# Transformer layer: sparse attention, retention, and seven-product squared-ReLU feed-forward in float32

A Trainium2 kernel in Tile, and a series of changes to it. Each change is traced through the code, then its result is given.

The kernel projects the input, runs attention and retention, and leaves the residual stream in the `hac` tiles, with an unscaled copy in the DRAM tiles `dH`. In the projections and the feed-forward each float32 product is done as three TensorE matmuls over high and low parts, split off mostly by ScalarE and VectorE. The feed-forward uses seven products per 2 by 2 block, except in `up(0)`, which does the plain eight: sixteen `up` steps send their operands to `dU` or keep them in `kept`, and eight groups of two `down` steps accumulate into the `ys` tiles. `norm` leaves the mean square plus `EPS` in `r2[0]`; `residual` adds `h` times that factor, and the last group multiplies by its reciprocal. Tiles share slots by tag, PSUM tiles go round rings of banks, and tracked dependencies and slot releases order the engines.

## The inputs

The reference program's inputs, by name, type and shape:

~~~text
x: float32 [1, 1024, 1024]
ln1_w: float32 [1, 1024]
w_in: float32 [1, 1024, 2840]
q_norm_w: float32 [1, 64]
k_norm_w: float32 [1, 3, 64]
cmp_pe_k: float32 [1, 32, 64]
cmp_pe_v: float32 [1, 32, 64]
cmp_wk1: float32 [1, 2048, 256]
cmp_wk2: float32 [1, 256, 64]
cmp_wv1: float32 [1, 2048, 256]
cmp_wv2: float32 [1, 256, 64]
ret_norm_w: float32 [1, 4, 128]
w_out: float32 [1, 1024, 1024]
ln2_w: float32 [1, 1024]
w_up: float32 [1, 1024, 4096]
w_down: float32 [1, 4096, 1024]
~~~

## The kernel

This version passes the check below. Parts that the changes do not touch are left out, as marked.

~~~python
import itertools
import math
from contextlib import ExitStack, nullcontext
import numpy as np
import concourse.bass as bass
import concourse.tile as tile
from concourse import mybir
from concourse._compat import with_exitstack
F32 = mybir.dt.float32
F32R = mybir.dt.float32r
I32 = mybir.dt.int32
AF = mybir.ActivationFunctionType
ALU = mybir.AluOpType
AX = mybir.AxisListType
PSUM = bass.MemoryType.PSUM
DRAM = bass.MemoryType.DRAM
S = 1024
D = 1024
NK = 8
NH = 8
NT = 8
FF = 4096
EPS = 1e-6
BIG = 1.0e30
WBUF, RBUF, XBUF, VBUF, PBUF, TBUF = 6, 2, 6, 2, 5, 4
SB, WOR, RL, RT = 3, 2, 5, 3
CR, RR, RR2, RATE = 0.5, 0.7, 1.0, [0.85, 0.6, 0.45, 0.4, 0.5, 0.6, 0.55, 0.4, 1.0]
BANKS = {"A1": [0, 1, 2, 3, 4], "M1": [5, 6], "C1": [7], "S2": [5, 6, 7], "T2": [0, 1, 2], "O2": [3], "A2": [4],
         "S3": [5, 6], "M3": [0, 1, 2], "A3": [4, 7, 3], "A4": [4, 7, 3, 5, 6, 2], "R4": [0, 1], "UX": [0, 1, 2], "UY": [3, 4, 7], "UZ": [5, 6], "DX": [2, 0, 1], "DY": [3, 4], "DZ": [5, 6, 7]}
PIECES = ["C", "KW", "Q0", "Q1", "RQ", "RK", "RVA", "RVB", "RG0", "RG1"]
TAB = {"C": 0, "KW": 1, "Q0": 1, "Q1": 1, "RQ": 2, "RK": 3}
WCOL = {"C": 16, "KW": 18, "Q0": 20, "Q1": 20}
RETW = 22
NVEC = 26
def weave(main, side, ratio):
    due = 0.0
    for _ in main:
        due += ratio
        while due >= 1.0:
            due -= 1.0
            if next(side, "end") == "end":
                due = -1e9
    for _ in side:
        pass
def blend(a, b, side, ratio):
    due = 0.0
    while True:
        x, y = next(a, "end"), next(b, "end")
        if x == "end" and y == "end":
            return
        due += ratio
        while due >= 1.0:
            due -= 1.0
            next(side, None)
def alternate(a, b):
    while True:
        x, y = next(a, "end"), next(b, "end")
        if x == "end" and y == "end":
            return
        yield
def staggered(gens):
    old = iter(())
    for g in gens:
        for step in g:
            yield
            if step == "tail":
                break
            next(old, None)
        yield from old
        old = g
    yield from old
def chain(*gens):
    for g in gens:
        yield from g
@with_exitstack
def hybrid_layer(ctx, tc, xT, x, wfm, wv, vecs, pe, w1, w2, w_out, w_up, w_down,
                 ident_d, bones_d, tabs, cmask_d, cau_d, win_d, tri_d, rowm_d, selc_d, out):
    nc = tc.nc
    dram = ctx.enter_context(tc.tile_pool(name="dram", bufs=1, space=DRAM))
    top = ctx.enter_context(tc.tile_pool(name="top", bufs=1))
    cst = ctx.enter_context(tc.tile_pool(name="cst", side="right", bufs=1))
    anchor = []
    def paced():
        return tc.issue_after(anchor[0]) if anchor else nullcontext()
    banks = ctx.enter_context(tc.tile_pool(name="banks", reuse_waits="tile", bufs=1, space=PSUM))
    class Ring:
        def widen(self):
            self.banks = itertools.cycle(BANKS["A2"] + BANKS["S2"][:2])
        def __init__(self, name):
            self.banks = itertools.cycle(BANKS[name])
        def tile(self, shape, dtype, name, tag=None):
            return banks.tile(shape, dtype, name=name, tag=f"bank{next(self.banks)}")
    def const(name, src, shape, pool):
        t = pool.tile(shape, F32, name=name)
        nc.gpsimd.dma_start(t, src)
        return t
    vec = top.tile([128, NVEC], F32, name="vec")
    nc.sync.dma_start(vec, vecs)
    ones = top.tile([128, 128], F32, name="ones")
    nc.vector.memset(ones, 1.0)
    dC = dram.tile([128, 2, 2, S + 64], F32R, name="dC")
    dK = dram.tile([128, 2, 2, S], F32R, name="dK")
    dQ = [dram.tile([128, 2, 2, S], F32R, name=f"dQ{g}") for g in range(2)]
    dRQ = dram.tile([128, 2, 2, S], F32R, name="dRQ")
    dRK = dram.tile([128, 2, 2, S], F32R, name="dRK")
    dRV = [dram.tile([NT, 128, 2, 2, 128], F32R, name=f"dRV{j}") for j in range(2)]
    dRG = [dram.tile([NT, 128, 2, 128], F32, name=f"dRG{j}") for j in range(2)]
    dV = dram.tile([NT, 128, 4, 2, 64], F32R, name="dV")
    dH = [dram.tile([128, S], F32, name=f"dH{o}") for o in range(NK)]
    dU = [[dram.tile([128, 2, 512], F32R, name=f"dU{p}{n}") for n in range(7)] for p in range(16)]
    dMix = [dram.tile([128, 2, S], F32R, name=f"dMix{j}") for j in range(4)]
    r1 = cst.tile([128, NT + 56], F32, name="r1")[:, :NT]
    r1sq = cst.tile([128, NT], F32, name="r1sq")
    nr1 = cst.tile([128, NT], F32, name="nr1")
    r1sq64 = cst.tile([128, NT], F32, name="r1sq64")
    gates = cst.tile([128, NT, 24], F32, name="gates")
    kcy = cst.tile([128, 2, 2, 64], F32R, name="kcy")
    vcs = [cst.tile([128, 2, 2, 64], F32R, name=f"vcs{g}") for g in range(2)]
    def head(d, h, part):
        return d[32 * h:32 * h + 32, part]
    def move(dst, src, q=None):
        return (q or nc.sync).dma_start(dst.bitcast(F32), src.bitcast(F32)).ins
    def fetch(tile, d, h, ts, swap=0):
        for part in range(2):
            at = 64 * (part ^ swap)
            move(tile[at:at + 64], head(d, h, part)[:, :, ts])
    def sub_lo(lo, src, hi, eng=nc.vector):
        eng.tensor_tensor(lo, src, hi.bitcast(F32), op=ALU.subtract)
    def rsqrt(pool, v, shape, tag):
        y = pool.tile(shape, F32, name=tag + "_y", tag=tag + "_y")
        a = pool.tile(shape, F32, name=tag + "_a", tag=tag + "_a")
        nc.vector.tensor_scalar(y.bitcast(I32), v.bitcast(I32), scalar1=-0.5, scalar2=1597463007.0,
                                op0=ALU.mult, op1=ALU.add)
        for n in range(3):
            nc.vector.tensor_tensor(a, y, y, op=ALU.mult)
            nc.vector.scalar_tensor_tensor(a, a, -0.5, v, op0=ALU.mult, op1=ALU.mult)
            nc.vector.scalar_tensor_tensor(v if n == 2 else y, a, 1.5, y, op0=ALU.add, op1=ALU.mult)
    st = ExitStack()
    xp = st.enter_context(tc.tile_pool(name="xp", reuse_waits="tile", bufs=1))
    wp = st.enter_context(tc.tile_pool(name="wp", reuse_waits="tile", bufs=WBUF))
    stage = ExitStack()
    sb = stage.enter_context(tc.tile_pool(name="sb", reuse_waits="tile", bufs=2))
    xhi = [xp.tile([128, S], F32R, name=f"xhi{k}") for k in range(NK)]
    xlo = [xp.tile([128, S], F32R, name=f"xlo{k}") for k in range(NK)]
# ... lines 145 to 147 left out
    def ahead():
        if len(chunks) < len(order):
            key = order[len(chunks)]
            chunks[key] = load_chunk(*key)
    def load_chunk(name, c):
# ... lines 153 to 155 left out
        raw = wp.tile([128, 560], F32, name=f"wr_{name}{c}", tag="wraw", bufs=RBUF)
        hi = wp.tile([128, 560], F32R, name=f"wh_{name}{c}", tag="whi")
        lo = wp.tile([128, 560], F32R, name=f"wl_{name}{c}", tag="wlo")
# ... lines 159 to 162 left out
    def prep_x(k):
        raw = xr.tile([128, S], F32, name=f"xraw{k}", tag="raw")
        for h in range(2):
            ts = slice(512 * h, 512 * h + 512)
            nc.sync.dma_start(raw[:, ts], xT[k][:, ts])
            nc.scalar.activation(xhi[k][:, ts], raw[:, ts], AF.Copy, scale=vec[:, k:k + 1])
            nc.vector.scalar_tensor_tensor(xlo[k][:, ts], raw[:, ts], vec[:, k:k + 1], xhi[k][:, ts].bitcast(F32),
                                           op0=ALU.mult, op1=ALU.subtract)
        return raw
    def add_squares(k, raw, acc):
        sq = acc if k == 0 else xr.tile([128, S], F32, name=f"xsq{k}", tag="xsq", bufs=2)
        nc.scalar.activation(sq, raw, AF.Square)
        if k:
            nc.vector.tensor_tensor(acc, acc, sq, op=ALU.add)
    def stats(acc):
        ssum = pms.tile([128, NT], F32, name="ssum", tag="pt")
        for t in range(NT):
            nc.tensor.matmul(ssum[:, t:t + 1], acc[:, 128 * t:128 * t + 128], ones[:, 0:1], start=True, stop=True)
        nc.vector.tensor_scalar(r1, ssum, scalar1=1.0 / D, scalar2=EPS, op0=ALU.mult, op1=ALU.add)
        rsqrt(cst, r1, [128, NT], "r1n")
        nc.vector.tensor_tensor(r1sq, r1, r1, op=ALU.mult)
        nc.vector.tensor_scalar(nr1, r1, scalar1=-1.0, scalar2=None, op0=ALU.mult)
        nc.vector.tensor_scalar(r1sq64, r1sq, scalar1=1.0 / 64, scalar2=None, op0=ALU.mult)
    def mm3(ps, name, t, k, half):
        wh, wl = (w[:, k % 4] for w in chunks[name, 2 * t + k // 4])
        ts = slice(half * 512, half * 512 + 512)
        nc.tensor.matmul(ps, wh, xhi[k][:, ts], start=k == 0, stop=False)
        nc.tensor.matmul(ps, wh, xlo[k][:, ts], start=False, stop=False)
        nc.tensor.matmul(ps, wl, xhi[k][:, ts], start=False, stop=k == NK - 1)
    tables = {}
    def load_tables(name):
        if name in TAB:
            for half in range(2):
                if (TAB[name], half) not in tables:
                    tab = tables[TAB[name], half] = sb.tile([128, 2, 512], F32, name=f"tab_{name}{half}", tag="tab")
                    nc.sync.dma_start(tab, tabs[TAB[name], half])
    def drain_rope(name, half, pA, pB):
# ... lines 200 to 203 left out
        t1 = sb.tile([128, 512], F32, name=f"t1_{name}{half}", tag="t1")
        t2 = sb.tile([128, 512], F32, name=f"t2_{name}{half}", tag="t2", bufs=1)
        t3 = sb.tile([128, 512], F32, name=f"t3_{name}{half}", tag="t3")
        t4 = sb.tile([128, 512], F32, name=f"t4_{name}{half}", tag="t4", bufs=1)
        if name in WCOL:
            raw = sb.tile([128, 2, 512], F32, name=f"raw_{name}{half}", tag="raw")
            sq = sb.tile([128, 2, 512], F32, name=f"sq_{name}{half}", tag="sq", bufs=1)
# ... lines 211 to 213 left out
            ss = pms.tile([128, 4, 4], F32, name=f"ss_{name}{half}", tag="pt")
# ... lines 215 to 217 left out
            s = sb.tile([128, 4, 4], F32, name=f"s_{name}{half}", tag="s")
# ... lines 219 to 227 left out
            sw = sb.tile([128, 16, 32], F32, name=f"sw_{name}{half}", tag="sw", bufs=1)
            nc.vector.tensor_copy(sw, s.rearrange("p t h -> p (t h)")[:, :, None].broadcast_to([128, 16, 32]))
            bc = pms.tile([128, 512], F32, name=f"bc_{name}{half}", tag="pt")
# ... lines 231 to 245 left out
        for j, o in ((0, t1), (1, t3)):
            stg = sb.tile([128, 2, 512], F32R, name=f"stg_{name}{half}{j}", tag="stg", bufs=SB)
# ... lines 248 to 250 left out
    def fm_piece(name, pp=None):
        load_tables(name)
        pp = pp or {}
        for t in range(2):
            for h in range(2):
                if (t, h) in pp:
                    continue
                p = pp[t, h] = pacc.tile([128, 512], F32, name=f"a_{name}{t}{h}", tag="acc")
# ... lines 259 to 267 left out
    def tm_piece(name):
        n = 280 if name == "V" else 256
        for t in range(NT):
            p = pacc.tile([128, 512], F32, name=f"a_{name}{t}", tag="acc")
# ... lines 272 to 282 left out
            if name[:2] == "RG":
                g = wp.tile([128, 2, 128], F32, name=f"g{name}{t}", tag="vs", bufs=VBUF)
# ... lines 285 to 288 left out
            stg = wp.tile([128, 512], F32R, name=f"vs{name}{t}", tag="vs", bufs=VBUF)
# ... lines 290 to 309 left out
    def compress():
        for g in range(2):
            nc.vector.memset(vcs[g].bitcast(F32), 0.0)
        w2r = cp.tile([128, 2, 2, 64], F32, name="w2r", bufs=1)
        nc.sync.dma_start(w2r, w2)
        w2h = cp.tile([128, 2, 2, 2, 64], F32R, name="w2h", bufs=1)
        w2l = cp.tile([128, 2, 2, 2, 64], F32R, name="w2l", bufs=1)
# ... lines 317 to 324 left out
        for kv in range(2):
            ext = cp.tile([128, 2, 2, S + 64], F32R, name=f"ext{kv}", tag="ext", bufs=1)
# ... lines 327 to 331 left out
            hid = cp.tile([128, 2, 2, 2, 64], F32R, name=f"hid{kv}", tag="hid", bufs=1)
            for hf in range(2):
                ps = pcp.tile([128, 2, 2, 66], F32, name=f"cps{kv}{hf}", tag="pt")
                for i in range(16):
                    if i % 4 == 0:
                        raw = cp.tile([128, 4, 128], F32, name=f"w1r{kv}{hf}{i}", tag="w1r", bufs=3)
# ... lines 338 to 341 left out
                        wh = cp.tile([128, 4, 128], F32R, name=f"w1h{kv}{hf}{i}", tag="w1h", bufs=3)
                        wl = cp.tile([128, 4, 128], F32R, name=f"w1l{kv}{hf}{i}", tag="w1l", bufs=3)
# ... lines 344 to 350 left out
                lo = cp.tile([128, 2, 66], F32, name=f"clo{kv}{hf}", tag="clo")
                pre = cp.tile([128, 2, 66], F32, name=f"cpre{kv}{hf}", tag="cpre")
                nc.scalar.copy(lo, ps[:, 1])
                nc.vector.tensor_tensor(pre, ps[:, 0], lo, op=ALU.add)
                act = cp.tile([128, 2, 64], F32, name=f"cact{kv}{hf}", tag="cact")
# ... lines 356 to 359 left out
            if kv == 0:
                ps = pcp.tile([128, 2, 64], F32, name="kcps", tag="pt")
# ... lines 362 to 366 left out
                both = cp.tile([128, 2, 64], F32R, name="kcb", bufs=1)
# ... lines 368 to 372 left out
            else:
                for g in range(2):
                    ps = pcp.tile([128, 64], F32, name=f"vcps{g}", tag="pt")
# ... lines 376 to 385 left out
    def retention(h, hf):
        half = slice(512 * hf, 512 * hf + 512)
        ry = rp.tile([128, 512], F32R, name=f"ry{h}{hf}", tag="ry", bufs=RL)
        rq = rp.tile([128, 512], F32R, name=f"rq{h}{hf}", tag="rq", bufs=RL)
        ryp = rp.tile([128, 512], F32R, name=f"ryp{h}{hf}", tag="ryp", bufs=RL)
        rv = rp.tile([128, 4, 2, 128], F32R, name=f"rv{h}{hf}", tag="rv", bufs=RL)
        rg = rp.tile([128, 4, 128], F32, name=f"rg{h}{hf}", tag="rg", bufs=RL)
# ... lines 393 to 400 left out
        if hf == 0:
            totals[h] = rp.tile([128, 128], F32, name=f"tot{h}", bufs=1)
        total = totals[h]
        yn = rp.tile([128, 4, 128], F32, name=f"yn{h}{hf}", tag="yn")
        for i in range(2):
            c, t0 = 2 * hf + i, 256 * i
            ps = psc.tile([128, 384], F32, name=f"ri{h}{c}", tag="s")
# ... lines 408 to 412 left out
            ih = rp.tile([128, 384], F32R, name=f"ih{h}{c}", tag="ih")
            il = rp.tile([128, 384], F32R, name=f"il{h}{c}", tag="il")
# ... lines 415 to 418 left out
            if c:
                sh = rp.tile([128, 2, 128], F32R, name=f"sh{h}{c}", tag="sh")
                nc.scalar.copy(sh[:, 0], total)
                sub_lo(sh[:, 1], total, sh[:, 0], nc.gpsimd)
            if c < 3:
                kd = rp.tile([128, 2, 2, 2, 64], F32R, name=f"kd{h}{c}", tag="kd")
                pt = pms.tile([128, 2, 128], F32, name=f"kp{h}{c}", tag="pt")
# ... lines 426 to 430 left out
            yc = pacc.tile([128, 2, 2, 128], F32, name=f"py{h}{c}", tag="acc")
# ... lines 432 to 442 left out
            if c < 3:
                state = pacc.tile([128, 512], F32, name=f"st{h}{c}", tag="acc")[:, :256]
# ... lines 445 to 455 left out
        bn = rp.tile([128, 4, 6], F32, name=f"bn{h}{hf}", tag="bn")
        mv = rp.tile([128, 4, 2], F32, name=f"mv{h}{hf}", tag="mv")
        v = rp.tile([128, 4], F32, name=f"vv{h}{hf}", tag="vv")
# ... lines 459 to 465 left out
        nb = rp.tile([128, 4], F32, name=f"nb{h}{hf}", tag="nb")
# ... lines 467 to 472 left out
        pb = pms.tile([128, 512], F32, name=f"rb{h}{hf}", tag="pt")
        for t in range(4):
            nc.tensor.transpose(pb[:, 128 * t:128 * t + 128], yn[:, t], ident)
        m2 = mixr[h, hf] = (mb if hf else ma).tile([128, 2, 512], F32R, name=f"mixr{h}{hf}", tag=f"m{h}")
# ... lines 477 to 480 left out
    def piece(name):
        return tm_piece(name) if name in ("V", "RVA", "RVB", "RG0", "RG1") else fm_piece(name)
    with ExitStack() as s1:
# ... lines 484 to 487 left out
        ps = {f: pacc.tile([128, 512], F32, name="a_%s%d%d" % f, tag="acc") for f in first}
        with tc.tile_pool(name="xr", side="right", reuse_waits="tile", bufs=XBUF) as xr:
            acc = xr.tile([128, S], F32, name="xacc", bufs=1)
# ... lines 491 to 509 left out
        pet = sb.tile([64, 2, 64], F32, name="pet", tag="t2", bufs=1)
        for kv in range(2):
            nc.sync.dma_start(pet[:, kv], pe[kv].rearrange("(j i) l -> i j l", j=2))
        peh = sb.tile([64, 2, 2, 64], F32R, name="peh", tag="t4", bufs=1)
# ... lines 514 to 518 left out
        with tc.tile_pool(name="cp", reuse_waits="tile", bufs=2) as cp:
# ... lines 520 to 522 left out
        ak = late.enter_context(tc.tile_pool(name="ak", side="right", reuse_waits="tile", bufs=3))
        ae = late.enter_context(tc.tile_pool(name="ae", side="right", reuse_waits="tile", bufs=1))
        def load_k(g, half):
            out = []
            ts = slice(512 * half, 512 * half + 512)
            for br in range(2):
                y = ak.tile([128, 512], F32R, name=f"y{br}{g}{half}", tag=f"y{br}")
                yp = ak.tile([128, 512], F32R, name=f"yp{br}{g}{half}", tag=f"yp{br}")
                fetch(y, dK, 2 * br + g, ts)
                fetch(yp, dK, 2 * br + g, ts, 1)
                out.append((y, yp))
            return out
        def load_v(g, half):
            v = ae.tile([128, 4, 2, 128], F32R, name=f"v{g}{half}", tag="v", bufs=3)
            for br in range(2):
                move(v[:, :, br], dV[4 * half:4 * half + 4, :, 2 * br + g].rearrange("t p a d -> p t (a d)"))
            return v
        def load_q(g, J):
            q = ae.tile([128, 4, 256], F32R, name=f"q{g}{J}", tag="q", bufs=2)
            for h in range(4):
                fetch(q[:, h], dQ[g], h, slice(256 * J, 256 * J + 256))
            return q
# ... lines 545 to 562 left out
    def attention(other):
        pcm, biases = {}, {}
        def compressed(g, J, q):
            bias = biases[g, J] = ap.tile([128, 2, 16], F32, name=f"sbias{g}{J}", tag="sbias")
            for u in range(2):
                t = 2 * J + u
                ps = psc.tile([128, 4, 2, 64], F32, name=f"sc{g}{t}", tag="s")
# ... lines 570 to 573 left out
                full = pcm[g, t] = ap.tile([128, 4, 64], F32, name=f"pcm{g}{t}", tag="pcm", bufs=4)
# ... lines 575 to 577 left out
                sm = ap.tile([128, 4, 4], F32, name=f"sm{g}{t}", tag="sm")
# ... lines 579 to 591 left out
                else:
                    nc.gpsimd.tensor_tensor(p, p, sm[:, 2, :, None].broadcast_to([128, 4, n]), op=ALU.mult)
                    yield
                    acc = ap.tile([128, 64], F32, name=f"pa{g}{t}", tag="pa", bufs=1)
                    sl = ap.tile([128, 16], F32, name=f"sl{g}{t}", tag="sl", bufs=1)
                    best = ap.tile([128, 8], F32, name=f"top{g}{t}", tag="top")
# ... lines 598 to 608 left out
        def scored(ps, qt, ks, c0, c1):
            for half in range(2):
                a, b = max(c0, 512 * half), min(c1, 512 * half + 512)
                if a < b:
                    for j in range(2):
                        nc.tensor.matmul(ps[:, a - c0:b - c0], qt, ks[half][j][:, a - 512 * half:b - 512 * half],
                                         start=j == 0, stop=j == 1)
        def scores(g, J, r, q, res):
            h = 4 * g + r
            ks, kw = ([keys.get((g, half), (None, None))[br] for half in range(2)] for br in range(2))
            sm = ap.tile([128, 3, 2, 2], F32, name=f"rs{J}{h}", tag="rs", bufs=4)
            mn = ap.tile([128, 2, 3], F32, name=f"mn{J}{h}", tag="mn", bufs=4)
            for u in range(2):
                t = 2 * J + u
                qt = q[:, r, u * 128:u * 128 + 128]
                buf = ap.tile([128, 1408], F32, name=f"p{J}{h}{u}", tag="p", bufs=PBUF)
                n = 128 * (t + 1)
                step = 0
                for col in range(0, n, 512):
                    w = min(512, n - col)
                    ps = psc.tile([128, 512], F32, name=f"ss{t}{h}{col}", tag="s")
# ... lines 630 to 654 left out
                ps = psc.tile([128, 512], F32, name=f"sw{t}{h}", tag="s")
# ... lines 656 to 671 left out
        def split_T(pt, w, nm):
            th = ap.tile([128, 512], F32R, name=f"th{nm}", tag="th", bufs=TBUF)
            tl = ap.tile([128, 512], F32R, name=f"tl{nm}", tag="tl", bufs=TBUF)
            nc.scalar.copy(th[:, :w], pt[:, :w])
            sub_lo(tl[:, :w], pt[:, :w], th[:, :w])
            return th, tl
        def cmp_T(g, J, rp_):
            pt = ppt.tile([128, 512], F32, name=f"ct{g}{J}{rp_}", tag="pt")
            for u in range(2):
                nc.tensor.transpose(pt[:, 128 * u:128 * u + 128],
                                    pcm[g, 2 * J + u][:, 2 * rp_:2 * rp_ + 2].rearrange("p a c -> p (a c)"), ident)
            ch = ap.tile([128, 256], F32R, name=f"ch{g}{J}{rp_}", tag="ch", bufs=1)
            cl = ap.tile([128, 256], F32R, name=f"cl{g}{J}{rp_}", tag="cl", bufs=1)
            nc.scalar.copy(ch, pt[:, :256])
            sub_lo(cl, pt[:, :256], ch)
            return ch, cl
        box = {}
        def values(g, J, r, res):
# ... lines 690 to 707 left out
            po = pov.tile([128, 256], F32, name=f"po{J}{h}", tag="o")
            todo = []
            def product():
                bank, parts, last = todo.pop(0)
                for n, (o, (kt, br, us, cols)) in enumerate(bank):
                    cs = slice(128 * us[0], 128 * us[-1] + 128)
                    end = last and n == len(bank) - 1
                    for q in parts:
                        mm = nc.tensor.matmul(po[:, cs], vals[g, kt // 4][:, kt % 4, br], q[:, o:o + 128 * len(us)],
                                              start=False, stop=end and q is parts[1])
                anchor[:] = [mm.ins]
            for i, bank in enumerate(banks):
                pt = ppt.tile([128, 512], F32, name=f"pt{J}{h}{i}", tag="pt")
# ... lines 721 to 736 left out
        def finish(J, h, po):
            hp, e = divmod(h, 2)
            if e == 0:
                box["m"] = ap.tile([128, 256], F32, name=f"mh{J}{hp}", tag="mh", bufs=1)
                box["t"] = ap.tile([128, 256], F32, name=f"mt{J}{hp}", tag="mt", bufs=1)
# ... lines 742 to 745 left out
            if e:
                m2 = ap.tile([128, 2, 256], F32R, name=f"m2{J}{hp}", tag="m2", bufs=1)
# ... lines 748 to 777 left out
    def load_wout(o, part, eng):
        raw = op.tile([128, 4, 128], F32, name=f"wor{o}{part}", tag="wor", bufs=WOR)
        nc.sync.dma_start(raw, w_out[o][:, 4 * part:4 * part + 4])
        wh = op.tile([128, 4, 128], F32R, name=f"woh{o}{part}", tag=f"woh{o}")
        wl = op.tile([128, 4, 128], F32R, name=f"wol{o}{part}", tag=f"wol{o}")
        nc.scalar.copy(wh, raw)
        sub_lo(wl, raw, wh, eng)
        wo[o, part] = wh, wl
    def load_mix(pool, hf):
        for k in range(4):
            m = mixa[k, hf] = pool.tile([128, 2, 512], F32R, name=f"mixa{k}{hf}", tag=f"m{k}")
            move(m, dMix[k][:, :, 512 * hf:512 * hf + 512])
    def product(p, o, part, mix, hf, ks=range(4)):
        wh, wl = wo[o, part]
        for k in ks:
            mh, ml = mix[k, hf][:, 0], mix[k, hf][:, 1]
            with paced():
                nc.tensor.matmul(p, wh[:, k], mh, start=k == ks[0], stop=False)
                nc.tensor.matmul(p, wh[:, k], ml, start=False, stop=False)
                nc.tensor.matmul(p, wl[:, k], mh, start=False, stop=k == ks[-1])
            yield
    def rows_a(hf):
        ts = slice(512 * hf, 512 * hf + 512)
        load_mix(mb if hf else ma, hf)
        for o in range(NK):
            p = pacc.tile([128, 512], F32, name=f"oa{o}{hf}", tag="acc")
# ... lines 804 to 809 left out
    def rows_r(hf, ks=range(4), then=None, order=range(NK)):
        ts = slice(512 * hf, 512 * hf + 512)
        for o in order:
            p = pacc.tile([128, 512], F32, name=f"ob{o}{hf}{ks[0]}", tag="acc")
            yield from product(p, o, 1, mixr, hf, ks)
            nc.vector.tensor_tensor(hac[o][:, ts], p, hac[o][:, ts], op=ALU.add)
            if then:
                then(o, hf)
            yield
    def early():
        nonlocal op, ma, hs
        st.close()
        hs = ctx.enter_context(tc.tile_pool(name="hs", reuse_waits="tile", bufs=1))
        r2.append(hs.tile([128, S], F32, name="r2"))
        ma = ctx.enter_context(tc.tile_pool(name="ma", reuse_waits="tile", bufs=1))
        op = mxs.enter_context(tc.tile_pool(name="op", reuse_waits="tile", bufs=1))
        for o in range(NK):
            hac.append(hs.tile([128, S], F32, name=f"hac{o}", tag=f"hac{o}"))
# ... lines 828 to 834 left out
    with ExitStack() as s1:
        ap = s1.enter_context(tc.tile_pool(name="at", side="right", reuse_waits="tile", bufs=2))
# ... lines 837 to 842 left out
    mb = mxs.enter_context(tc.tile_pool(name="mb", reuse_waits="tile", bufs=1))
    with ExitStack() as s1:
        rp = s1.enter_context(tc.tile_pool(name="rp", side="right", reuse_waits="tile", bufs=RT))
# ... lines 846 to 850 left out
    NU, NG = 16, 8
    raws = ctx.enter_context(tc.tile_pool(name="raws", side="right", reuse_waits="tile", bufs=3))
    ups = ExitStack()
    hp_ = ups.enter_context(tc.tile_pool(name="hp", side="right", reuse_waits="tile", bufs=1))
    fw = ups.enter_context(tc.tile_pool(name="fw", side="right", reuse_waits="tile", bufs=1))
    hhi = {n: [hp_.tile([128, 512], F32R, name=f"bh{n}{m}") for m in range(4)] for n in ("11", "21", "T2")}
    hlo = {"T2": [hp_.tile([128, 512], F32R, name=f"blT2{m}") for m in range(4)]}
    mas = [ma.tile([128, 2, 512], F32R, name=f"bl{k}", tag=f"m{k}") for k in range(4)]
    for i, n in enumerate(("11", "21")):
        hlo[n] = [t[:, i] for t in mas]
    def split(to, raw):
        nc.scalar.copy(to[0], raw)
        sub_lo(to[1], raw, to[0])
    def minus(out, a, b, op=ALU.subtract):
        nc.vector.tensor_tensor(out, a, b, op=op)
    def quarter(half, m, hf):
        return hac[4 * half + m][:, 512 * hf:512 * hf + 512]
    def raw_tile(nm):
        return raws.tile([128, S], F32, name=nm, tag="raw")
    def scaled(o, hf):
        ts = slice(512 * hf, 512 * hf + 512)
        nc.gpsimd.dma_start(dH[o][:, ts], hac[o][:, ts])
        nc.scalar.activation(hac[o][:, ts], hac[o][:, ts], AF.Copy, scale=vec[:, 8 + o:9 + o])
    def part(n, m):
        return hhi[n][m], hlo[n][m]
    def early_sums(m):
        t2 = fw.tile([128, 512], F32, name=f"t2{m}", tag="s", bufs=2)
        minus(quarter(0, m, 0), quarter(0, m, 1), quarter(0, m, 0))
        minus(t2, quarter(1, m, 1), quarter(0, m, 0))
        split(part("T2", m), t2)
        minus(quarter(1, m, 0), quarter(1, m, 0), t2)
    def late_sums():
        for m in range(4):
            split(part("T1", m), quarter(0, m, 0))
        for m in range(4):
            minus(quarter(0, m, 1), quarter(1, m, 1), quarter(0, m, 1))
            split(part("T3", m), quarter(0, m, 1))
        for m in range(4):
            split(part("T4", m), quarter(1, m, 0))
# ... lines 890 to 894 left out
    def spot(name, shape=(128, 2, 512), dtype=F32R):
        pool, tag = next(spots)
        return places[pool].tile(list(shape), dtype, name=name, tag=tag)
    def operand(p, n):
        i = next(slots[max(0, p - NU + 3)])
        pool, tag = (hs, f"hac{i}") if i < 8 else (fw, f"wo{i}")
        t = pool.tile([128, 2, 512], F32R, name=f"w{n}_{p}", tag=tag)
        return t[:, 0], t[:, 1]
    wu, wr = {}, {}
    def fetch_up(p):
        if p < NU:
            wr[p] = [raw_tile(f"raw{p}{i}") for i in range(2)]
            for i, t in enumerate(wr[p]):
                nc.sync.dma_start(t, w_up[2 * p + i].rearrange("p k c -> p (k c)"))
    def blocks(p):
        return [t[:, 512 * j:512 * j + 512] for t in wr[p] for j in range(2)]
    def first_up(p):
        if p >= NU:
            return
        wu[p] = {}
        for n, t in zip(("11", "12") if p else ("11", "12", "21", "22"), blocks(p)):
            wu[p][n] = operand(p, n)
            split(wu[p][n], t)
    def sums_up(p):
        a1, a2, b1, b2 = blocks(p)
        s1 = fw.tile([128, 512], F32, name=f"s{p}", tag="s", bufs=2)
# ... lines 921 to 930 left out
    def up(p):
        w = wu[p]
        def product(ps, wn, hn, first):
            wh, wl = w[wn]
            for m in range(4):
                cs = slice(128 * m, 128 * m + 128)
                bh, bl = part(hn, m)
                nc.tensor.matmul(ps, wh[:, cs], bh, start=first and m == 0, stop=False, skip_group_check=not first)
                nc.tensor.matmul(ps, wh[:, cs], bl, start=False, stop=False, skip_group_check=not first)
                nc.tensor.matmul(ps, wl[:, cs], bh, start=False, stop=m == 3, skip_group_check=not first)
        def temp(nm):
            return fp.tile([128, 512], F32, name=f"{nm}{p}", tag="tmp", bufs=11)
        def relu2(out, src):
            nc.scalar.activation(out, src, AF.Relu)
            nc.scalar.activation(out, out, AF.Square)
        def keep(n, t):
            if p == NU - 1:
                kept[n] = spot(f"k{n}_{p}")
                split((kept[n][:, 0], kept[n][:, 1]), t)
                return
            to = hs.tile([128, 2, 512], F32R, name=f"k{n}_{p}", tag=f"hac{next(stages[p >= NU - 3])}")
            split((to[:, 0], to[:, 1]), t)
            move(dU[p][n], to, nc.gpsimd)
        def sums(u11, u12, u22):
            minus(u11, u12, u11)
            keep(3, u11)
            minus(u12, u22, u12)
            keep(4, u12)
            minus(u22, u22, u11)
            keep(2, u22)
        def last(u21, t2):
            keep(1, u21)
            minus(u21, u21, t2)
            keep(6, u21)
        if p == 0:
            us = []
            for hf, pair in ((0, ("11", "21")), (1, ("12", "22"))):
                for i, ring in enumerate((px, py_)):
                    ps = ring.tile([128, 512], F32, name=f"pp{hf}{i}")
# ... lines 970 to 979 left out
        x = px.tile([128, 512], F32, name=f"px{p}")
        z = pz.tile([128, 512], F32, name=f"pz{p}")
# ... lines 982 to 988 left out
        y = py_.tile([128, 512], F32, name=f"py{p}")
        product(x, "S2", "T2", False)
        u12 = temp("u12")
        nc.scalar.copy(u12, x)
        product(y, "S1", "T1", True)
        u22 = temp("u22")
        nc.scalar.copy(u22, y)
        yield
        product(x, "S3", "T3", False)
        nc.vector.tensor_tensor(u22, x, u22, op=ALU.add)
        relu2(u22, u22)
# ... lines 1000 to 1010 left out
    hr = ups.enter_context(tc.tile_pool(name="hr", side="right", reuse_waits="tile", bufs=1))
    def both(pool, n, tag):
        hhi[n] = [pool.tile([128, 512], F32R, name=f"bh{n}{m}", tag=f"h{tag}{m}") for m in range(4)]
        hlo[n] = [pool.tile([128, 512], F32R, name=f"bl{n}{m}", tag=f"l{tag}{m}") for m in range(4)]
    for n in ("12", "22"):
        both(hr, n, n)
    fetch_up(0)
    for o in range(NK):
        scaled(o, 0)
        split(part("21" if o >= 4 else "11", o % 4), quarter(o // 4, o % 4, 0))
    first_up(0)
    pacc = Ring("A4")
    def ready(o, hf):
        scaled(o, 1)
        split(part("22" if o >= 4 else "12", o % 4), quarter(o // 4, o % 4, 1))
# ... lines 1026 to 1028 left out
    fp = ctx.enter_context(tc.tile_pool(name="fp", reuse_waits="tile", bufs=2))
    hq = ups.enter_context(tc.tile_pool(name="hq", side="right", reuse_waits="tile", bufs=1))
    for n in ("T1", "T4"):
        both(hq, n, n)
    def norm():
        for o in range(NK):
            h = raw_tile(f"hs{o}")
            nc.sync.dma_start(h, dH[o])
            if o == 0:
                nc.scalar.activation(r2[0], h, AF.Square)
            else:
                nc.scalar.activation(h, h, AF.Square)
                nc.vector.tensor_tensor(r2[0], r2[0], h, op=ALU.add)
            yield
        for hf in range(2):
            r = r2[0][:, 512 * hf:512 * hf + 512]
            ps = pz.tile([128, 512], F32, name=f"pr{hf}")
            nc.tensor.matmul(ps, ones, r, start=True, stop=True)
            nc.vector.tensor_scalar(r, ps, scalar1=1.0 / D, scalar2=EPS, op0=ALU.mult, op1=ALU.add)
            yield
    plain = up(0)
    next(plain)
    fetch_up(1)
    first_up(1)
# ... lines 1053 to 1056 left out
    for _ in plain:
        pass
    pairs = [(0, NU - 1)] + [(2 * g - 1, 2 * g) for g in range(1, NG)]
    def load_w(g, c, parts, q=nc.gpsimd):
        cols = slice(256 * c, 256 * c + 256)
        for k, p in enumerate(pairs[g]):
            for i, to in enumerate(parts):
                q.dma_start(to(k), w_down[2 * p + i].rearrange("p (h n) -> p h n", h=2)[:, :, cols])
    def sums_w(b):
        minus(b[3], b[4], b[6], ALU.add)
        minus(b[2], b[3], b[0])
        minus(b[4], b[0], b[4])
        minus(b[5], b[1], b[2])
    def by_half(t):
        return t.rearrange("p (q n) -> p q n", q=2)
    def first_w():
        t = [fw.tile([128, 2, 2, 256], F32, name=f"wq0{i}", tag=f"wo{8 + i}") for i in range(4)]
        load_w(0, 0, [lambda q: t[0][:, :, q], lambda q: t[1][:, :, q]], nc.sync)
        b = {n: t[i][:, j].rearrange("p q n -> p (q n)")
             for i, ns in enumerate(((0, 4), (1, 6), (3, 2), (5,))) for j, n in enumerate(ns)}
        yield
        def put(n, i=None):
            if i is None:
                w0[n] = [fp.tile([128, 512], F32R, name=f"w0{n}{j}", tag="tmp", bufs=11) for j in range(2)]
            else:
                to = hs.tile([128, 2, 512], F32R, name=f"w0{n}", tag=f"hac{i}")
                w0[n] = [to[:, 0], to[:, 1]]
            split(w0[n], b[n])
        sums_w(b)
        for n in (0, 3, 5):
            put(n)
        yield
        put(2)
        put(4)
        put(1, 2)
        yield
        put(6, 3)
        yield
        yield
    sums, w0 = norm(), {}
    for p in range(1, NU):
        fetch_up(p + 1)
        ahead = first_w() if p == NU - 1 else itertools.repeat(None)
        next(ahead)
        sums_up(p)
        for _ in up(p):
            next(ahead)
        first_up(p + 1)
        if p >= 4:
            next(sums, None)
    ups.close()
    with ExitStack() as s1:
        fd = s1.enter_context(tc.tile_pool(name="fd", reuse_waits="tile", bufs=1))
        dx, dy, dz = Ring("DX"), Ring("DY"), Ring("DZ")
        def wide(n, g, c, dtype=F32R):
            return fd.tile([128, 7, 2, 256], dtype, name=f"{n}_{g}{c}", tag=n if n == "wq" else f"{n}{c}")
        parts_w = {(g, c): [wide(n, g, c) for n in ("wh", "wl")] for g, c in ((1, 0), (0, 1))}
        places["fd"], early, raw_w = fd, {}, {}
        for k in (10, 9, 8, 7, 0, 1, 2, 3, 4, 5, 6):
            if k == 8:
                raw_w[0, 1] = wide("wq", 0, 1, F32)
            early[k] = fd.tile([128, 2, 512], F32R, name=f"u{'0' if k < 7 else '1'}{k}", tag=f"u{k}")
        for _ in range(11):
            next(spots)
        early = [early[k] for k in range(11)]
        def later_w(g, c):
            wq = raw_w.pop((g, c), None) or wide("wq", g, c, F32)
            wh, wl = parts_w.pop((g, c), None) or [wide(n, g, c) for n in ("wh", "wl")]
            load_w(g, c, [lambda q: wq[:, 0:5:4, q], lambda q: wq[:, 1:7:5, q]])
            sums_w({n: wq[:, n] for n in range(7)})
            for part in (slice(0, 3), slice(3, 7)):
                split((wh[:, part], wl[:, part]), wq[:, part])
            return {n: (wh[:, n], wl[:, n]) for n in range(7)}
        def load_u(g, order):
            ops = {}
            for n in order:
                for q, p in enumerate(pairs[g]):
                    if (g, q) == (0, 1):
                        ops[n, q] = kept[n]
                        continue
                    ops[n, q] = early.pop(0) if early else spot(f"u{g}{n}{q}")
                    move(ops[n, q], dU[p][n])
            return ops
        def down(ps, ws, us, n, j, first):
            cs = slice(128 * j, 128 * j + 128)
            wh, wl = ws[n]
            for q in range(2):
                u = us[n, q]
                nc.tensor.matmul(ps, wh[:, q, cs], u[:, 0], start=first and q == 0, stop=False, skip_group_check=not first)
                nc.tensor.matmul(ps, wl[:, q, cs], u[:, 0], start=False, stop=False, skip_group_check=not first)
                nc.tensor.matmul(ps, wh[:, q, cs], u[:, 1], start=False, stop=q == 1, skip_group_check=not first)
        def add(g, ps, o, hf, first, last):
            ts = slice(512 * hf, 512 * hf + 512)
            y = ys[o][:, ts]
            if g == 0 and first:
                nc.scalar.copy(y, ps)
                return
            nc.vector.tensor_tensor(y, ps, y, op=ALU.add)
            if g == NG - 1 and last:
                nc.vector.tensor_tensor(y, y, inverse[hf], op=ALU.mult)
                nc.sync.dma_start(out[o][:, ts], y)
        def residual(h, o, hf):
            ts = slice(512 * hf, 512 * hf + 512)
            minus(h[:, ts], h[:, ts], r2[0][:, ts], ALU.mult)
            minus(ys[o][:, ts], ys[o][:, ts], h[:, ts], ALU.add)
        inverse, tiles, halves = [], iter(range(NK)), []
        ORDER = (0, 1, 2, 3, 4, 5, 6)
        ws = {n: [by_half(t) for t in w0[n]] for n in range(7)}
        us = load_u(0, (0, 3, 5, 2, 4, 1, 6))
        ys = [hs.tile([128, S], F32, name=f"y{o}", tag=f"hac{o}") for o in (0, 1, 4, 5, 2, 3, 6, 7)]
        ys = [ys[i] for i in (0, 1, 4, 5, 2, 3, 6, 7)]
        for g in range(NG):
            for c in range(2):
                nxt = later_w(g + c, 1 - c) if g + c < NG else None
                if c and g + 1 < NG:
                    nus = load_u(g + 1, ORDER)
                if (not c and 0 < g < NG - 1) or (g, c) in ((0, 1), (3, 1)):
                    o = next(tiles)
                    h = spot(f"h{o}", (128, S), F32)
                    nc.sync.dma_start(h, dH[o])
                    halves += [(h, o, 0), (h, o, 1)]
                due = {5: 1} if not c else {3: 1} if g not in (0, 3) else {1: 1, 3: 1, 5: 1}
                x, y, z = ([r.tile([128, 512], F32, name=f"{n}{g}{c}{j}") for j in range(2)]
                           for n, r in (("dx", dx), ("dy", dy), ("dz", dz)))
                for n in ORDER if g or c else (0, 3, 5, 2, 4, 1, 6):
                    ps = y if n in (3, 5) else z if n == 1 else x
                    for j in range(2):
# ... lines 1184 to 1186 left out
                        else:
                            k = 2 * c + j
                            to, hf, where = {1: (k, 0, "fl"), 2: (k, 1, "f"), 3: (k + 4, 1, "f"), 4: (k + 4, 1, "l"),
                                             5: (k, 1, "l"), 6: (k + 4, 0, "fl")}[n]
                            add(g, ps[j], to, hf, ("f" in where) if (g or c) else n in (1, 3, 5, 6), "l" in where)
                    if n in due and halves:
                        residual(*halves.pop(0))
                    if (g, c) == (0, 1) and n in (2, 6):
                        t = fp.tile([128, 512], F32, name=f"inv{n}", tag="tmp", bufs=11)
                        nc.vector.reciprocal(t, r2[0][:, 512 * len(inverse):512 * len(inverse) + 512])
                        inverse.append(t)
                ws = nxt
            us = nus
_NAMES = ["xT", "x", "wfm", "wv", "vecs", "pe", "w1", "w2", "w_out", "w_up", "w_down",
          "ident", "bones", "tabs", "cmask", "cau", "winm", "tri", "rowm", "selc"]
def _constants():
    f = np.float32
    t = np.arange(S)
    inv = (10000.0 ** (-np.arange(32, dtype=np.float64) / 32)).astype(f)
    ang = t.astype(f)[:, None] * inv[None, :]
    cos, sin = np.cos(ang).T, np.sin(ang).T
    tabs = np.empty((4, 128, 2, S), f)
    tabs[1, :, 0], tabs[1, :, 1] = np.tile(cos, (4, 1)), np.tile(sin, (4, 1))
# ... lines 1210 to 1238 left out
def _layout(x, ln1_w, w_in, q_norm_w, k_norm_w, cmp_pe_k, cmp_pe_v, cmp_wk1, cmp_wk2, cmp_wv1, cmp_wv2,
            ret_norm_w, w_out, ln2_w, w_up, w_down):
    a = np.asarray
    xs = a(x)[0]
    w = a(w_in)[0]
    lo, hi = np.arange(32), np.arange(32, 64)
    def pair(starts):
        return np.concatenate([s + lo for s in starts] + [s + hi for s in starts])
    cols = {"C": pair([512, 576, 640, 704]), "KW": pair([768, 832, 1024, 1088]),
            "Q0": pair([0, 64, 128, 192]), "Q1": pair([256, 320, 384, 448]),
            "RQ": pair([1304 + 64 * h for h in range(4)]), "RK": pair([1560 + 64 * h for h in range(4)]),
# ... lines 1250 to 1252 left out
    def chunks(m):
        return m.reshape(4, 2, 128, m.shape[1]).transpose(0, 2, 1, 3).reshape(4, 128, -1)
    def columns(m):
        return m.reshape(2, 4, 128, 2, 128).transpose(3, 0, 2, 1, 4).reshape(4, 128, 512)
# ... lines 1257 to 1266 left out
    w2 = np.stack([a(cmp_wk2)[0], a(cmp_wv2)[0]]).reshape(2, 2, 128, 64).transpose(2, 0, 1, 3)
    def tiles(m):
        return m.reshape(8, 128, -1, 128).transpose(2, 1, 0, 3)
    arrs = dict(
        xT=xs.T.reshape(8, 128, S), x=xs.reshape(8, 128, D), wfm=wfm, wv=wv,
        vecs=np.concatenate(vecs, 1), pe=np.tile(np.stack([a(cmp_pe_k)[0].T, a(cmp_pe_v)[0].T]), (1, 1, 2)),
# ... lines 1273 to 1275 left out
def kernel(**inputs):
# ... lines 1277 to 1281 left out
    for n in _NAMES:
        feed[f"in_{n}"] = arrs[n]
        args.append(nc.dram_tensor(f"in_{n}", arrs[n].shape, mybir.dt.from_np(arrs[n].dtype),
                                   kind="ExternalInput").ap())
    args.append(nc.dram_tensor("out_0", (8, 128, S), F32, kind="ExternalOutput").ap())
# ... lines 1287 to 1292 left out
~~~

## The check

Each version is built for the chip and then run in the instruction-level simulator with its race detector on. The run must end, and the outputs must be finite and agree with the reference within bounds. A version can fail by a data race (a PSUM bank conflict among them), a semaphore race, a deadlock, NaN or inf, wrong values, a read of memory that it has not written, or a refusal by the build. The simulator fills memory that was never written with NaN and refuses most reads of bytes that still belong to an earlier tile. Tile gives a tile its slot at its first write; tiles of one tag take their slots in the order in which the code first writes them, while other ready work may be reordered; a deadlock over slots is found when the kernel is built.

## Change 1, to the kernel above

~~~diff
--- before.py
+++ after.py
@@ -1155,11 +1155,15 @@
             if g == NG - 1 and last:
                 nc.vector.tensor_tensor(y, y, inverse[hf], op=ALU.mult)
                 nc.sync.dma_start(out[o][:, ts], y)
-        def residual(h, o, hf):
+        def residual(o, hf):
             ts = slice(512 * hf, 512 * hf + 512)
-            minus(h[:, ts], h[:, ts], r2[0][:, ts], ALU.mult)
-            minus(ys[o][:, ts], ys[o][:, ts], h[:, ts], ALU.add)
-        inverse, tiles, halves = [], iter(range(NK)), []
+            h = spot(f"h{o}{hf}", (128, 512), F32)
+            nc.sync.dma_start(h, dH[o][:, ts])
+            yield
+            minus(h, h, r2[0][:, ts], ALU.mult)
+            minus(ys[o][:, ts], ys[o][:, ts], h, ALU.add)
+            yield
+        inverse, halves = [], [(o, hf) for hf in range(2) for o in range(NK)]
         ORDER = (0, 1, 2, 3, 4, 5, 6)
         ws = {n: [by_half(t) for t in w0[n]] for n in range(7)}
         us = load_u(0, (0, 3, 5, 2, 4, 1, 6))
@@ -1170,12 +1174,9 @@
                 nxt = later_w(g + c, 1 - c) if g + c < NG else None
                 if c and g + 1 < NG:
                     nus = load_u(g + 1, ORDER)
-                if (not c and 0 < g < NG - 1) or (g, c) in ((0, 1), (3, 1)):
-                    o = next(tiles)
-                    h = spot(f"h{o}", (128, S), F32)
-                    nc.sync.dma_start(h, dH[o])
-                    halves += [(h, o, 0), (h, o, 1)]
-                due = {5: 1} if not c else {3: 1} if g not in (0, 3) else {1: 1, 3: 1, 5: 1}
+                now = [residual(*halves.pop(0)) for _ in range((2 if (2 * g + c) % 3 == 2 else 1) if 0 < g < NG - 1 else 0)]
+                for r in now:
+                    next(r)
                 x, y, z = ([r.tile([128, 512], F32, name=f"{n}{g}{c}{j}") for j in range(2)]
                            for n, r in (("dx", dx), ("dy", dy), ("dz", dz)))
                 for n in ORDER if g or c else (0, 3, 5, 2, 4, 1, 6):
@@ -1189,9 +1190,9 @@
                             to, hf, where = {1: (k, 0, "fl"), 2: (k, 1, "f"), 3: (k + 4, 1, "f"), 4: (k + 4, 1, "l"),
                                              5: (k, 1, "l"), 6: (k + 4, 0, "fl")}[n]
                             add(g, ps[j], to, hf, ("f" in where) if (g or c) else n in (1, 3, 5, 6), "l" in where)
-                    if n in due and halves:
-                        residual(*halves.pop(0))
-                    if (g, c) == (0, 1) and n in (2, 6):
+                    for r in now[:n in (3, 5)]:
+                        next(now.pop(0))
+                    if (g, c) == (0, 1) and n in (1, 4):
                         t = fp.tile([128, 512], F32, name=f"inv{n}", tag="tmp", bufs=11)
                         nc.vector.reciprocal(t, r2[0][:, 512 * len(inverse):512 * len(inverse) + 512])
                         inverse.append(t)
~~~

The change splits the eight residual loads into sixteen half-width tiles, issued one or two per step over the middle groups and consumed after products 3 and 5, and moves the reciprocals to products 1 and 4. Two things are to be checked: whether every slot the longer `spot` sequence hands out is freed without a cycle, and whether all sixteen `residual` generators finish before the final multiply by `inverse`.

Seven `kept` tiles take the first places of `spots`, and eleven more are skipped for `u0` to `u10`, so the rotation, whose definition is among the lines left out, comes to eighteen places; tag `raw`, with three slots, is taken as its first three. Up to `load_u(6, ORDER)` there are 10 + 5·14 operand requests and 12 residual ones. Counted from 0, its two n = 6 operands are numbers 90 and 91, and 90 = 5·18, so both hold `raw`. A residual at (5, 1) takes the third slot and frees it. Number 108, the last operand of group 7, reuses it. Number 109 is `residual(7, 1)`, issued at (6, 1); it falls eighteen after 91, so it also needs `raw`, whose slots then hold 90, 91 and 108.

It needs product 6 of (6, 1), j = 1, to finish with a group 6 operand. That product writes `x[1]`, so it waits for the `add` of n = 4. That `add` updates `ys[7]` half 1 after `residual(7, 1)`, consumed at n = 3, has updated it. The residual waits for its load, and the load waits for the slot. The circle is closed.

The generators count 4·2 + 8 = 16, each with two `next` calls, but what the sixteenth traces in its second call can never run.

Verdict: it deadlocks.

Result: the version deadlocked.

~~~text
DeadlockException: Deadlock detected!
Tile h71_13328 (needed by I-13329, InstDMACopy from kernel.py::1161) is waiting for a slot of tag 'raw' of pool 'raws' (bufs=3); all of that tag's slots are held by u660_13046, u661_13048, u761_13326.
Tile wh_71_13437 (needed by I-13447, InstTensorCopy from kernel.py::862) is waiting for a slot of tag 'wh1' of pool 'fd' (bufs=1); all of that tag's slots are held by wh_61_13163.
If the tiles on a line above must be live at the same time, raise bufs= for their tag or give some of them another tag.
  line 1288, in kernel: with tile.TileContext(nc, schedule_with_timeline_sim=True) as tc:
~~~

## Change 2, to the kernel above

~~~diff
--- before.py
+++ after.py
@@ -1057,11 +1057,11 @@
     for _ in plain:
         pass
     pairs = [(0, NU - 1)] + [(2 * g - 1, 2 * g) for g in range(1, NG)]
-    def load_w(g, c, parts, q=nc.gpsimd):
+    def load_w(g, c, parts):
         cols = slice(256 * c, 256 * c + 256)
-        for k, p in enumerate(pairs[g]):
+        for q, p in enumerate(pairs[g]):
             for i, to in enumerate(parts):
-                q.dma_start(to(k), w_down[2 * p + i].rearrange("p (h n) -> p h n", h=2)[:, :, cols])
+                nc.sync.dma_start(to(q), w_down[2 * p + i].rearrange("p (h n) -> p h n", h=2)[:, :, cols])
     def sums_w(b):
         minus(b[3], b[4], b[6], ALU.add)
         minus(b[2], b[3], b[0])
@@ -1071,7 +1071,7 @@
         return t.rearrange("p (q n) -> p q n", q=2)
     def first_w():
         t = [fw.tile([128, 2, 2, 256], F32, name=f"wq0{i}", tag=f"wo{8 + i}") for i in range(4)]
-        load_w(0, 0, [lambda q: t[0][:, :, q], lambda q: t[1][:, :, q]], nc.sync)
+        load_w(0, 0, [lambda q: t[0][:, :, q], lambda q: t[1][:, :, q]])
         b = {n: t[i][:, j].rearrange("p q n -> p (q n)")
              for i, ns in enumerate(((0, 4), (1, 6), (3, 2), (5,))) for j, n in enumerate(ns)}
         yield
@@ -1083,11 +1083,12 @@
                 w0[n] = [to[:, 0], to[:, 1]]
             split(w0[n], b[n])
         sums_w(b)
-        for n in (0, 3, 5):
-            put(n)
-        yield
+        put(0, 6)
+        put(3)
+        put(5, 7)
         put(2)
         put(4)
+        yield
         put(1, 2)
         yield
         put(6, 3)
@@ -1111,11 +1112,10 @@
         def wide(n, g, c, dtype=F32R):
             return fd.tile([128, 7, 2, 256], dtype, name=f"{n}_{g}{c}", tag=n if n == "wq" else f"{n}{c}")
         parts_w = {(g, c): [wide(n, g, c) for n in ("wh", "wl")] for g, c in ((1, 0), (0, 1))}
-        places["fd"], early, raw_w = fd, {}, {}
-        for k in (10, 9, 8, 7, 0, 1, 2, 3, 4, 5, 6):
-            if k == 8:
-                raw_w[0, 1] = wide("wq", 0, 1, F32)
-            early[k] = fd.tile([128, 2, 512], F32R, name=f"u{'0' if k < 7 else '1'}{k}", tag=f"u{k}")
+        raw_w = {(0, 1): wide("wq", 0, 1, F32)}
+        places["fd"] = fd
+        early = {k: fd.tile([128, 2, 512], F32R, name=f"u{'0' if k < 7 else '1'}{k}", tag=f"u{k}")
+                 for k in (10, 9, 8, 7, 0, 1, 2, 3, 4, 5, 6)}
         for _ in range(11):
             next(spots)
         early = [early[k] for k in range(11)]
@@ -1153,13 +1153,12 @@
                 return
             nc.vector.tensor_tensor(y, ps, y, op=ALU.add)
             if g == NG - 1 and last:
-                nc.vector.tensor_tensor(y, y, inverse[hf], op=ALU.mult)
+                nc.vector.tensor_tensor(y, y, r2[0][:, ts], op=ALU.mult)
                 nc.sync.dma_start(out[o][:, ts], y)
         def residual(h, o, hf):
             ts = slice(512 * hf, 512 * hf + 512)
             minus(h[:, ts], h[:, ts], r2[0][:, ts], ALU.mult)
             minus(ys[o][:, ts], ys[o][:, ts], h[:, ts], ALU.add)
-        inverse, tiles, halves = [], iter(range(NK)), []
         ORDER = (0, 1, 2, 3, 4, 5, 6)
         ws = {n: [by_half(t) for t in w0[n]] for n in range(7)}
         us = load_u(0, (0, 3, 5, 2, 4, 1, 6))
@@ -1170,12 +1169,11 @@
                 nxt = later_w(g + c, 1 - c) if g + c < NG else None
                 if c and g + 1 < NG:
                     nus = load_u(g + 1, ORDER)
-                if (not c and 0 < g < NG - 1) or (g, c) in ((0, 1), (3, 1)):
-                    o = next(tiles)
+                o = 2 * (g - 2) + c
+                h = None
+                if 0 <= o < NK:
                     h = spot(f"h{o}", (128, S), F32)
                     nc.sync.dma_start(h, dH[o])
-                    halves += [(h, o, 0), (h, o, 1)]
-                due = {5: 1} if not c else {3: 1} if g not in (0, 3) else {1: 1, 3: 1, 5: 1}
                 x, y, z = ([r.tile([128, 512], F32, name=f"{n}{g}{c}{j}") for j in range(2)]
                            for n, r in (("dx", dx), ("dy", dy), ("dz", dz)))
                 for n in ORDER if g or c else (0, 3, 5, 2, 4, 1, 6):
@@ -1189,12 +1187,11 @@
                             to, hf, where = {1: (k, 0, "fl"), 2: (k, 1, "f"), 3: (k + 4, 1, "f"), 4: (k + 4, 1, "l"),
                                              5: (k, 1, "l"), 6: (k + 4, 0, "fl")}[n]
                             add(g, ps[j], to, hf, ("f" in where) if (g or c) else n in (1, 3, 5, 6), "l" in where)
-                    if n in due and halves:
-                        residual(*halves.pop(0))
-                    if (g, c) == (0, 1) and n in (2, 6):
-                        t = fp.tile([128, 512], F32, name=f"inv{n}", tag="tmp", bufs=11)
-                        nc.vector.reciprocal(t, r2[0][:, 512 * len(inverse):512 * len(inverse) + 512])
-                        inverse.append(t)
+                    if h is not None and n in (3, 5):
+                        residual(h, o, n == 5)
+                    if g == NG - 2 and not c and n in (2, 6):
+                        r = r2[0][:, 512 * (n == 6):512 * (n == 6) + 512]
+                        nc.vector.reciprocal(r, r)
                 ws = nxt
             us = nus
 _NAMES = ["xT", "x", "wfm", "wv", "vecs", "pe", "w1", "w2", "w_out", "w_up", "w_down",
~~~

The change issues all `load_w` transfers from `nc.sync`, moves and advances the `w0` splits, requests `wq` before the `u` tiles in `fd`, reschedules residuals, and inverts `r2[0]` in place. Two things are to be checked: whether the new `w0`, `wq` and `spot` placements get their slots without a cyclic wait, and whether every `residual` reads `r2[0]` before its reciprocal and every final multiply after it.

`w0` operands 0, 5, 1 and 6 sit in `hac6`, `hac7`, `hac2` and `hac3`; operands 3, 2 and 4 take six of the 11 `tmp` slots. `up(15)` asks for no `hac` slot after `put`, because `keep` uses `spot` at `p == NU - 1`. Step (0, 0) first writes `ys` 4, 5, 0 and 1; `ys` 2, 3, 6 and 7 come at (0, 1), after every product that reads `w0`. `wq` keeps its own tag, and a load into it waits for the preceding split or, the first time, for tiles of the closed `ups` pools, none of which waits for it.

Requests to `spots` rotate over eighteen places. At (3, 1), (4, 1) and (5, 1) `h` replaces an n = 6 operand of the running group, and at (2, 1) an n = 5 one. Product 6 waits for the `add` of n = 4, on half 1, while the residual before it, at n = 3, is for half 0. Product 5 waits for an `add` that precedes that residual. Neither product waits for the load.

`o = 2 * (g - 2) + c` puts all sixteen residuals in groups 2 to 5. Both halves are inverted at (6, 0), and the final multiplies are in group 7.

Verdict: it passes the check.

Result: the version passed the check.

## Change 3, to the kernel above

~~~diff
--- before.py
+++ after.py
@@ -1153,13 +1153,12 @@
                 return
             nc.vector.tensor_tensor(y, ps, y, op=ALU.add)
             if g == NG - 1 and last:
-                nc.vector.tensor_tensor(y, y, inverse[hf], op=ALU.mult)
+                nc.vector.tensor_tensor(y, y, r2[0][:, ts], op=ALU.mult)
                 nc.sync.dma_start(out[o][:, ts], y)
         def residual(h, o, hf):
             ts = slice(512 * hf, 512 * hf + 512)
             minus(h[:, ts], h[:, ts], r2[0][:, ts], ALU.mult)
             minus(ys[o][:, ts], ys[o][:, ts], h[:, ts], ALU.add)
-        inverse, tiles, halves = [], iter(range(NK)), []
         ORDER = (0, 1, 2, 3, 4, 5, 6)
         ws = {n: [by_half(t) for t in w0[n]] for n in range(7)}
         us = load_u(0, (0, 3, 5, 2, 4, 1, 6))
@@ -1170,12 +1169,11 @@
                 nxt = later_w(g + c, 1 - c) if g + c < NG else None
                 if c and g + 1 < NG:
                     nus = load_u(g + 1, ORDER)
-                if (not c and 0 < g < NG - 1) or (g, c) in ((0, 1), (3, 1)):
-                    o = next(tiles)
+                o = 2 * (g - 2) + c
+                h = None
+                if 0 <= o < NK:
                     h = spot(f"h{o}", (128, S), F32)
                     nc.sync.dma_start(h, dH[o])
-                    halves += [(h, o, 0), (h, o, 1)]
-                due = {5: 1} if not c else {3: 1} if g not in (0, 3) else {1: 1, 3: 1, 5: 1}
                 x, y, z = ([r.tile([128, 512], F32, name=f"{n}{g}{c}{j}") for j in range(2)]
                            for n, r in (("dx", dx), ("dy", dy), ("dz", dz)))
                 for n in ORDER if g or c else (0, 3, 5, 2, 4, 1, 6):
@@ -1189,12 +1187,11 @@
                             to, hf, where = {1: (k, 0, "fl"), 2: (k, 1, "f"), 3: (k + 4, 1, "f"), 4: (k + 4, 1, "l"),
                                              5: (k, 1, "l"), 6: (k + 4, 0, "fl")}[n]
                             add(g, ps[j], to, hf, ("f" in where) if (g or c) else n in (1, 3, 5, 6), "l" in where)
-                    if n in due and halves:
-                        residual(*halves.pop(0))
-                    if (g, c) == (0, 1) and n in (2, 6):
-                        t = fp.tile([128, 512], F32, name=f"inv{n}", tag="tmp", bufs=11)
-                        nc.vector.reciprocal(t, r2[0][:, 512 * len(inverse):512 * len(inverse) + 512])
-                        inverse.append(t)
+                    if h is not None and n in (3, 5):
+                        residual(h, o, n == 5)
+                    if g == NG - 2 and n in (4, 6):
+                        r = r2[0][:, 512 * c + 256 * (n == 6):][:, :256]
+                        nc.vector.reciprocal(r, r)
                 ws = nxt
             us = nus
 _NAMES = ["xT", "x", "wfm", "wv", "vecs", "pe", "w1", "w2", "w_out", "w_up", "w_down",
~~~

The change drops the `inverse` tiles for an in-place reciprocal of `r2[0]` in quarters during group `NG - 2`, and loads one residual tile per step in groups 2 to 5. Two things are to be checked: whether the reordered `spot` requests for `h` and the `load_u` operands find slots without a cyclic wait, and whether every `residual` precedes the reciprocal that overwrites its factor.

Seven `kept` tiles and the eleven places passed by `next(spots)` make a rotation of eighteen. After them `load_u` makes 10 requests for group 1 and 14 for each later group, with one `h` per step of groups 2 to 5. At c = 0 the `h` lands on an operand of a finished group at (2, 0), (3, 0) and (4, 0), and at (5, 0) on a `raw` slot that an earlier residual tile has freed. At c = 1 it lands on one of the running group: n = 5, q = 1 at (2, 1), and n = 6, q = 0 at (3, 1), (4, 1) and (5, 1).

Those loads wait for product 5 or 6 of their own step. Product 6 waits for the `add` of n = 4 to read `x`, and that `add` updates half 1. The residual placed before it, at n = 3, works on half 0, since `n == 5` is false. Product 5 waits for the `add` of n = 3, which precedes the residual. Neither product waits for the load, so there is no circle.

`o = 2 * (g - 2) + c` runs from 0 to 7 within groups 2 to 5. The four reciprocals stand in group 6 and start at columns 0, 256, 512 and 768. The final multiplies stand in group 7, so each reader sees the value it needs.

Verdict: it passes the check.

Result: the version passed the check.

## Change 4, on top of change 3

~~~diff
--- before.py
+++ after.py
@@ -1086,10 +1086,10 @@
         for n in (0, 3, 5):
             put(n)
         yield
-        put(2)
-        put(4)
-        put(1, 2)
+        put(2, 0)
+        put(1, 1)
         yield
+        put(4, 2)
         put(6, 3)
         yield
         yield
~~~

The change moves `w0` operands 2, 1 and 4 to tags `hac0`, `hac1` and `hac2`, and delays the split of operand 4 by one yield. Two things are to be checked: whether the `ys` tiles sharing `hac0` and `hac1` can be first written without waiting on products queued behind them, and whether earlier holders of those tags in `up` are released before `put` writes.

Step (0, 0) runs products in the order 0, 3, 5, 2, 4, 1, 6. The copy after n = 5 is the first write of `ys[0]` and `ys[1]`, in `hac0` and `hac1`, which `w0[2]` and `w0[1]` hold. Product 2 adds to `x` straight after product 0, which has no `add`, so it runs and frees `hac0`. `ys[1]` waits for product 1. The `add` of n = 2 into `ys[1]` waits with it, and so does product 4 into `x[1]`. Product 1, however, adds to `z`, which the copy of `x` after product 0 fills, and needs that copy, `w0[1]`, its `us` operands and the `DZ` banks 5 and 6, whose `UZ` holders wait for no `ys` tile. It uses neither `x` nor `y`, so it is ready work and goes ahead; `hac1` is released and the chain ends. `w0[4]` and `w0[6]` share tags with `ys[2]` and `ys[3]`, which are first written at (0, 1).

Earlier holders of these tags are `operand` tiles, read by `up` products, and staged `k` tiles, read by moves into `dU`. None reads `w0`. `up(15)` requests no `hac` slot after `put`, because `keep` takes `spot` at `p == NU - 1`, and `w0` leaves five of the 11 `tmp` slots free.

Verdict: it passes the check.

Result: the version passed the check.

## Change 5, on top of change 2

~~~diff
--- before.py
+++ after.py
@@ -26,7 +26,7 @@
 SB, WOR, RL, RT = 3, 2, 5, 3
 CR, RR, RR2, RATE = 0.5, 0.7, 1.0, [0.85, 0.6, 0.45, 0.4, 0.5, 0.6, 0.55, 0.4, 1.0]
 BANKS = {"A1": [0, 1, 2, 3, 4], "M1": [5, 6], "C1": [7], "S2": [5, 6, 7], "T2": [0, 1, 2], "O2": [3], "A2": [4],
-         "S3": [5, 6], "M3": [0, 1, 2], "A3": [4, 7, 3], "A4": [4, 7, 3, 5, 6, 2], "R4": [0, 1], "UX": [0, 1, 2], "UY": [3, 4, 7], "UZ": [5, 6], "DX": [2, 0, 1], "DY": [3, 4], "DZ": [5, 6, 7]}
+         "S3": [5, 6], "M3": [0, 1, 2], "A3": [4, 7, 3], "A4": [4, 7, 3, 5, 6, 2], "R4": [0, 1], "UX": [0, 1, 2], "UY": [3, 4, 7], "UZ": [5, 6], "DX": [0, 1, 2], "DY": [3, 4], "DZ": [5, 6, 7]}
 PIECES = ["C", "KW", "Q0", "Q1", "RQ", "RK", "RVA", "RVB", "RG0", "RG1"]
 TAB = {"C": 0, "KW": 1, "Q0": 1, "Q1": 1, "RQ": 2, "RK": 3}
 WCOL = {"C": 16, "KW": 18, "Q0": 20, "Q1": 20}
~~~

The change reorders the banks of ring `DX` to 0, 1, 2 in the version that loads weights from `nc.sync` and places `w0[0]` and `w0[5]` in `hac6` and `hac7`. Two things are to be checked: whether banks 0 and 1 are released by their `up`-phase holders for the first `dx` pair, and whether successive `dx` pairs rotate through the three banks without a cyclic wait.

In the version it starts from, `put` sends operands 0, 5, 1 and 6 to `hac6`, `hac7`, `hac2` and `hac3`. Only 3, 2 and 4 go to `tmp`: six of 11 slots, which leaves five for the temporaries of `up(15)`. Banks 0, 1 and 2 serve both `UX` and `DX`, so the first `dx` pair may meet an `x` tile of the last `up` steps. Its readers, such as `nc.scalar.copy(u12, x)`, write those temporaries or, in `nc.scalar.copy(z, x)`, a tile of ring `UZ`. `sums` and `last` name at most five of them, `u11`, `u12`, `u22`, `u21` and `t2`, so none has to wait for a slot held by `w0`. No reader needs banks 0 or 1 for a `dx` tile first, so both are released.

Over the sixteen steps the pairs are 0 and 1, 2 and 0, 1 and 2, and again. Each j = 1 tile takes the bank of the preceding step's j = 0 tile, and each j = 0 tile that of the j = 1 tile two steps back. Both holders end with the `add` for n = 6 of their own step, which reads `ps[j]` and `ys` and nothing from a later step. The waits run only backwards.

Verdict: it passes the check.

Result: the version passed the check.

## Change 6, to the kernel above

~~~diff
--- before.py
+++ after.py
@@ -1153,7 +1153,7 @@
                 return
             nc.vector.tensor_tensor(y, ps, y, op=ALU.add)
             if g == NG - 1 and last:
-                nc.vector.tensor_tensor(y, y, inverse[hf], op=ALU.mult)
+                nc.vector.tensor_tensor(y, y, r2[0][:, ts], op=ALU.mult)
                 nc.sync.dma_start(out[o][:, ts], y)
         def residual(h, o, hf):
             ts = slice(512 * hf, 512 * hf + 512)
~~~

The change makes the final scaling in `add` multiply by `r2[0]` instead of the `inverse` tiles, which are still computed. Two things are to be checked: whether `r2[0]` holds the reciprocal of mean square plus `EPS` when the last group reaches `add`, and whether the `inverse` tiles, now without a reader, leave the slots of tag `tmp` correctly released.

`r2[0]` is written only in `norm`: the squares, their sum over the eight `dH` tiles, and then `nc.vector.tensor_scalar(r, ps, scalar1=1.0 / D, scalar2=EPS, ...)`. From then on it holds m, the mean square plus `EPS`. `residual` only reads it, and the reciprocal at (0, 1) writes its result into a fresh tile `t`, leaving `r2[0]` alone. When group 7 reaches `add`, the new line therefore multiplies by m.

`ys` then holds the unnormalised feed-forward sum y plus h·m. The wanted result is (y + h·m) / m = y/m + h. The line gives y·m + h·m², so both terms are off by a factor m squared, for every token whose m is not 1.

The `inverse` tiles are still written at n = 2 and n = 6 of (0, 1), where the step (0, 0) products have already read the `w0` tiles in `tmp`. They take two of its 11 slots, and no `tmp` tile is requested after them, so nothing waits for their slots. The kernel ends, with wrong values.

Verdict: it gives wrong values.

Result: the version gave wrong values.

~~~text
output 0 (1, 1024, 1024): relative error 9.741e+03 (under 2e-2 is asked for); farthest at (0, 411, 626): -9156001.0 for -519.343505859375
~~~
